# Hybrid SSD and mLSTM block with a grouped mixture of experts

A Trainium2 kernel in Tile, and a series of changes to it. Each change is traced through the code, then its result is given.

The kernel runs an SSD and mLSTM mixer over 2048 tokens in blocks of 512, then routes each token to two of 32 experts and writes normalised rows to `out`. In `moe`, indirect DMAs gather an expert's token rows from `x1d` into `xgs`, TensorE turns them through the two `sc` slots of `ps_s`, and each fp32 operand is split into a high and a low part for the matmuls. Each expert has a first tile of 128 rows and, where `ns[i] > 2`, a second tile inside conditional blocks. The letters of `HEAD`, `ORDER` and `LAST` give the sequence of steps for iterations 0, 1 to 30 and 31, traced under `tc.manual_schedule()`. Semaphores follow from the tracked reads and writes of tiles, and a tile waits for a slot of its tag at its first write.

## The inputs

The reference program's inputs, by name, type and shape:

~~~text
x: float32 [1, 2048, 1024]
norm1_w: float32 [1, 1024]
w_in: float32 [1, 1024, 6688]
ssd_conv_w: float32 [1, 4, 1536]
ssd_conv_b: float32 [1, 1536]
ssd_dt_bias: float32 [1, 16]
ssd_a_log: float32 [1, 16]
ssd_d: float32 [1, 16]
ssd_norm_w: float32 [1, 1024]
ml_conv_w: float32 [1, 4, 2048]
ml_conv_b: float32 [1, 2048]
ml_i_bias: float32 [1, 8]
ml_f_bias: float32 [1, 8]
ml_norm_w: float32 [1, 1024]
w_out: float32 [1, 2048, 1024]
norm2_w: float32 [1, 1024]
router_g_w: float32 [1, 1024, 4]
router_g_b: float32 [1, 4]
router_e_w: float32 [1, 1024, 32]
router_e_b: float32 [1, 32]
exp_w_gate: float32 [1, 32, 1024, 512]
exp_w_up: float32 [1, 32, 1024, 512]
exp_w_down: float32 [1, 32, 512, 1024]
norm_f_w: float32 [1024]
~~~

## The kernel

This version passes the check below. Parts that the changes do not touch are left out, as marked.

~~~python
from contextlib import ExitStack
from itertools import chain, islice
import concourse.bass as bass
import concourse.tile as tile
from concourse import mybir
from concourse._compat import with_exitstack
F32 = mybir.dt.float32
F32R = mybir.dt.float32r
I32 = mybir.dt.int32
U32 = mybir.dt.uint32
AF = mybir.ActivationFunctionType
OP = mybir.AluOpType
PSUM = bass.MemoryType.PSUM
DRAM = bass.MemoryType.DRAM
D = 1024
S = 2048
T = 512
NB = S // T
L = 128
NC = T // L
KD = D // 128
SH = 16
MH = 8
NE = 32
ASIDE = (4, 5, 6, 7, 24, 25, 26, 27)
NG = 4
NL = NE + NG
GE = NE // NG
FE = 512
EPS = 1e-6
NEG = -1e30
Z0, X0, B0, DT0, Q0, K0, V0, O0, I0 = 0, 1024, 2048, 2560, 2576, 3600, 4624, 5648, 6672
KSCALE = 128 ** -0.5
RAW, WK = 6, 14
ENGS = (mybir.EngineType.PE, mybir.EngineType.Activation, mybir.EngineType.DVE, mybir.EngineType.Pool)
ORDER = '.A.EB.HKC..r.Xa..D.b.dYePFzsg..Qm'
HEAD = 'AEB......TCaS.r...D.bdYeF'
LAST = 'HKd.e.PgQ..tA..B..C....uayDhkbpdKlejfgv+owxq'
NQ = 4
FIRST, START = 6, 8
WB = 5
def bc(ap, shape):
    return ap.to_broadcast(shape)
@with_exitstack
def hybrid_block_kernel(ctx, tc, x, norm1_w, w_in, ssd_conv_w, ssd_conv_b, ssd_dt_bias, ssd_a_log,
# ... lines 46 to 49 left out
    V, A, G, PE = nc.vector, nc.scalar, nc.gpsimd, nc.tensor
    dbg = dbg or {}
    consts = ctx.enter_context(tc.tile_pool(name="consts", bufs=1))
    dram = ctx.enter_context(tc.tile_pool(name="dram", bufs=1, space=DRAM))
    x1d = dram.tile([S, D], F32, name="x1d")
    accd = dram.tile([S, D], F32, name="accd")
    rx, mx = ExitStack(), ExitStack()
    rt = rx.enter_context(tc.tile_pool(name="rt", bufs=1, side="right"))
    ps_s = ctx.enter_context(tc.tile_pool(name="ps_s", bufs=2, space=PSUM))
    ps_y = ctx.enter_context(tc.tile_pool(name="ps_y", bufs=2, space=PSUM))
    pers = mx.enter_context(tc.tile_pool(name="pers", bufs=1))
    hp = mx.enter_context(tc.tile_pool(name="hp", bufs=2))
    ring = mx.enter_context(tc.tile_pool(name="ring", bufs=6))
    blk = mx.enter_context(tc.tile_pool(name="blk", bufs=1))
    gcol = mx.enter_context(tc.tile_pool(name="gcol", bufs=2))
    wp = mx.enter_context(tc.tile_pool(name="wp", bufs=2))
    tmp = mx.enter_context(tc.tile_pool(name="tmp", bufs=2))
    ps_acc = mx.enter_context(tc.tile_pool(name="ps_acc", bufs=4, space=PSUM))
    def sc(shape, name):
        return ps_s.tile(shape, F32, name=name, tag="sc")
    def x_load(b):
        xt = []
        for i in range(4):
            if i % 2 == 0:
                xi = ring.tile([128, 2, D], F32, name="xi", tag="ring")
            nc.sync.dma_start(xi[:, i % 2, :], x[b * T + i * 128:b * T + i * 128 + 128, :])
            xt.append(xi[:, i % 2, :])
        return xt
    x0 = x_load(0)
    it = tmp.tile([128, 128], I32, name="it", tag="ta")
    G.iota(it, pattern=[[1, 128]], base=0, channel_multiplier=-1)
    ident = consts.tile([128, 128], F32, name="ident")
    V.tensor_scalar(ident, it, 0.0, None, op0=OP.is_equal)
    tri = pers.tile([128, 128], F32, name="tri")
    V.tensor_scalar(tri, it, 0.0, None, op0=OP.is_ge)
    neg = pers.tile([128, 128], F32, name="neg")
    V.tensor_scalar(neg, tri, 1.0, -NEG, op0=OP.subtract, op1=OP.mult)
    ones = consts.tile([128, 128], F32, name="ones")
    V.memset(ones, 1.0)
    selA = pers.tile([128, 24], F32R, name="selA")
    V.tensor_tensor(selA[:, 0:16], ident[:, 0:16], ident[:, 32:48], op=OP.add)
    V.tensor_tensor(selA[:, 16:24], ident[:, 64:72], ident[:, 96:104], op=OP.add)
    selB = pers.tile([128, 8], F32R, name="selB")
    V.tensor_tensor(selB, ident[:, 0:8], ident[:, 32:40], op=OP.add)
    tris = consts.tile([128, 128], F32, name="tris")
    V.tensor_scalar(tris, it, 0.0, None, op0=OP.is_gt)
    eio = consts.tile([128, NE], F32, name="eio")
    G.iota(eio, pattern=[[1, NE]], base=0, channel_multiplier=0, allow_small_or_imprecise_dtypes=True)
    gio = consts.tile([128, NE], F32, name="gio")
    G.iota(gio, pattern=[[1, NG], [0, NE // NG]], base=0, channel_multiplier=0,
           allow_small_or_imprecise_dtypes=True)
    tio = consts.tile([128, S // 128], F32, name="tio")
    G.iota(tio, pattern=[[128, S // 128]], base=0, channel_multiplier=1, allow_small_or_imprecise_dtypes=True)
    lst = dram.tile([NL * S, 8], I32, name="lst")
    ohs = consts.tile([128, NL], F32, name="ohs")
    V.memset(ohs, 0.0)
    eti = consts.tile([128, 2, NE], I32, name="eti")
    etf = consts.tile([128, 2, 3, NE], F32, name="etf")
    enz = consts.tile([128, 4, 3, 8], I32, name="enz")
    slz = consts.tile([128, 4, 3], I32, name="slz")
    cnt = consts.tile([1, 2 * NL + 2], I32, name="cnt")
    pcol = consts.tile([128, 172], F32, name="pcol")
    gb = pers.tile([128, 32], F32, name="gb")
    coef = pers.tile([128, 24], F32, name="coef")
    dco = pers.tile([128, SH], F32, name="dco")
    wg = pers.tile([128, KD, 64], F32R, name="wg")
    selg = pers.tile([64, 32], F32, name="selg")
    V.tensor_tensor(selg, ident[0:64, 0:32], ident[0:64, 32:64], op=OP.add)
    wr = consts.tile([128, KD, 36], F32, name="wr")
    rb = consts.tile([128, 36], F32, name="rb")
    CW_S, CW_M, CB_S, CB_M, N1, NS, NM, N2 = 0, 48, 112, 124, 140, 148, 156, 164
    if True:
        rows = tmp.tile([128, 2, 128], F32, name="rows", tag="th", bufs=3)
        V.memset(rows, 0.0)
        def prow(at, src, n):
            r, j = at % 124, at // 124
            G.dma_start(rows[r:r + n, j, :], src)
# ... lines 127 to 140 left out
        def brow(dst, src):
            nc.sync.dma_start(dst, src.to_broadcast([128, src.shape[1]]))
# ... lines 143 to 150 left out
        wgr = tmp.tile([128, KD, 32], F32, name="wgr", tag="cacc")
# ... lines 152 to 165 left out
    def rsqrt_steps(pool, o, v, n, pool_engine=False):
        s = pool.tile([128, n], I32, name="rs_i", tag="rs_i", bufs=2)
# ... lines 168 to 170 left out
        t = pool.tile([128, n], F32, name="rs_t", tag="rs_t", bufs=2)
# ... lines 172 to 186 left out
    def rsqrt(pool, o, v, n):
        for _ in rsqrt_steps(pool, o, v, n):
            pass
    hist = pers.tile([128, 28, 3], F32, name="hist")
    G.memset(hist, 0.0)
    st = pers.tile([128, 2, T], F32, name="st")
    G.memset(st, 0.0)
    cst = pers.tile([128, MH, 129], F32, name="cst")
    G.memset(cst, 0.0)
    mlast = pers.tile([8, 1], F32, name="mlast")
    V.memset(mlast, NEG)
    zro = tmp.tile([128, T], F32, name="zro", tag="th", bufs=3)
    V.memset(zro, 0.0)
    br1 = pers.tile([128, T], F32R, name="br1")
    V.tensor_copy(br1, zro)
    br2 = pers.tile([128, T], F32R, name="br2")
    V.tensor_copy(br2, zro)
    def split(hi, lo, src, w=None):
        if w is None:
            A.copy(hi, src)
            V.tensor_tensor(lo, src, hi.bitcast(F32), op=OP.subtract)
        else:
            A.activation(hi, src, AF.Copy, scale=w)
            V.scalar_tensor_tensor(lo, src, w, hi.bitcast(F32), op0=OP.mult, op1=OP.subtract)
    loads = []
    def wpieces(w, r0, nk, c0, scale=None):
        for kp in range(nk // 2):
            raw = wp.tile([128, 2, T], F32, name="raw", tag="raw")
            a = r0 + kp * 256
            loads.append(nc.sync.dma_start(raw, w[a:a + 256, c0:c0 + T].rearrange("(k p) c -> p k c", p=128)))
            for k in range(2):
                hi = wp.tile([128, T], F32R, name="whi", tag="whi", bufs=WB)
                lo = wp.tile([128, T], F32R, name="wlo", tag="wlo", bufs=WB)
# ... lines 220 to 222 left out
    def accs():
        return [ps_acc.tile([128, T], F32, name="acc", tag="acc") for _ in range(4)]
# ... lines 225 to 243 left out
    def conv(ps, ct, dest):
        n, cw, c, b = (12, CW_S, ct, CB_S + ct) if ct < 12 else (16, CW_M, ct - 12, CB_M + ct - 12)
        w = [pcol[:, cw + k * n + c:cw + k * n + c + 1] for k in range(4)]
        raw = tmp.tile([128, T + 3], F32, name="craw", tag="craw", bufs=4)
# ... lines 248 to 255 left out
        t = tmp.tile([128, T], F32, name="cth", tag="th", bufs=3)
# ... lines 257 to 264 left out
    def spaced(steps, first, every=1):
        for _ in range(first):
            yield
        for _ in steps:
            for _ in range(every):
                yield
    def whole(steps):
        for _ in steps:
            pass
    def h_prep(xt, hs):
        ssq = gcol.tile([128, 4, 2], F32, name="ssq")
        sst = gcol.tile([128, 4], F32, name="sst")
        rst = gcol.tile([128, 4], F32, name="rst")
        two = [[hp.tile([128, 4, T], F32R, name=n, tag=n) for n in ("hh", "hl")] for q in range(2)]
        hs += [[t[:, k % 4, :] for t in two[k // 4]] for k in range(KD)]
        for i in range(4):
            junk = tmp.tile([128, T], F32, name="junk", tag="th", bufs=3)
# ... lines 282 to 299 left out
    def gates1(hs, to):
        gp = ps_y.tile([64, T], F32, name="gp", tag="py")
# ... lines 302 to 306 left out
        gs = tmp.tile([64, T], F32, name="gs", tag="cacc")
# ... lines 308 to 312 left out
        gg = gcol.tile([128, NC, 32], F32, name="gg")
        V.tensor_tensor(gg, gt, bc(gb[:, None, :], [128, NC, 32]), op=OP.add)
        sa = rt.tile([128, NC, 24], F32, name="sa")
        V.tensor_copy(sa[:, :, 0:16], gg[:, :, 0:16])
        V.tensor_scalar(sa[:, :, 16:24], gg[:, :, 24:32], -1.0, None, op0=OP.mult)
        sy = rt.tile([128, NC, 24], F32, name="sy")
        V.scalar_tensor_tensor(sy, sa, -1.0, sa, op0=OP.mult, op1=OP.max)
        A.activation(sy, sy, AF.Exp, scale=-1.0)
        sd = rt.tile([128, NC, 24], F32, name="sd")
# ... lines 322 to 325 left out
        sq = rt.tile([128, NC, 24], F32, name="sq")
# ... lines 327 to 331 left out
        dt = gcol.tile([128, NC, 24], F32, name="dt")
        V.scalar_tensor_tensor(dt, sq, 2.0, sa, op0=OP.mult, op1=OP.add)
        ad = gcol.tile([128, NC, 24], F32, name="ad")
        V.tensor_tensor(ad, dt, bc(coef[:, None, :], [128, NC, 24]), op=OP.mult)
        to += [gg, dt, ad]
    def gates2(gg, dt, ad, to):
# ... lines 338 to 342 left out
        cs = gcol.tile([128, 2, NC, 24], F32, name="cs")
        V.tensor_copy(cs.rearrange("p t c h -> p t (c h)"), cp)
        cum, tot = cs[:, 0], cs[:, 1]
        eacs = gcol.tile([128, NC, SH], F32, name="eacs")
        A.activation(eacs, cum[:, :, 0:16], AF.Exp)
        etot = gcol.tile([128, NC, SH], F32, name="etot")
        A.activation(etot, tot[:, :, 0:16], AF.Exp)
        dec = gcol.tile([128, NC, SH], F32, name="dec")
        V.tensor_tensor(dec, tot[:, :, 0:16], cum[:, :, 0:16], op=OP.subtract)
        A.activation(dec, dec, AF.Exp)
        vs = gcol.tile([128, NC, MH], F32, name="vs")
        V.tensor_tensor(vs, gg[:, :, 16:24], cum[:, :, 16:24], op=OP.subtract)
        def to_rows(src, n, name):
            r = sc([n, T], name)
            for c in range(NC):
                PE.transpose(r[:, c * L:c * L + L], src[:, c, :], ident)
            return r
        def split_rows(dst, at, n, src):
            A.copy(dst[at:at + n], src)
            V.tensor_tensor(dst[at + 32:at + 32 + n], src, dst[at:at + n].bitcast(F32), op=OP.subtract)
        split_rows(br1, 0, 16, to_rows(cum[:, :, 0:16], 16, "ra"))
        yield
        lf = tmp.tile([8, T], F32, name="lf", tag="cacc")
        A.copy(lf, to_rows(ad[:, :, 16:24], 8, "rl"))
        mr = tmp.tile([8, T + 1], F32, name="mr", tag="craw", bufs=4)
# ... lines 368 to 371 left out
        ur = tmp.tile([8, T], F32, name="ur", tag="cacc")
        V.tensor_tensor(ur, to_rows(cum[:, :, 16:24], 8, "rf"), mr[:, 1:], op=OP.subtract)
        ir = tmp.tile([8, T], F32, name="ir", tag="cacc")
# ... lines 375 to 383 left out
        enm = gcol.tile([128, NC, MH], F32, name="enm")
# ... lines 385 to 387 left out
    def base():
        for t in range(2):
            raw = tmp.tile([128, NE, 8], I32, name="eraw", tag="th", bufs=3)
            after(nc.sync.dma_start(raw, lst[0:NE * S, :].rearrange("(e s) w -> s e w", s=S)[t * 128:t * 128 + 128]),
                  scat)
            V.tensor_copy(etf[:, t, 0, :], raw[:, :, 0])
            for v in range(2):
                V.tensor_copy(etf[:, t, 1 + v, :], raw.bitcast(F32)[:, :, 3 + v])
    def route_half(n, x1, r, alloc):
        if n == 0:
            r["s2"] = rt.tile([128, 4, 2], F32, name="s2")
            r["l0"] = rt.tile([128, 4, 36], F32, name="l0")
        pl = ps_y.tile([128, 4, 36], F32, name="pl", tag="py")
        prev = None
        for i in range(5):
            if i < 4:
                junk = alloc([128, T], F32, name="junk", tag="th", bufs=3)
                A.activation(junk, x1[:, i, n * T:n * T + T], AF.Square, accum_out=r["s2"][:, i, n:n + 1])
                tp = sc([128, 4, 128], "tr")
                for k in range(4):
                    PE.transpose(tp[:, k, :], x1[:, i, (4 * n + k) * 128:(4 * n + k) * 128 + 128], ident)
                xT = alloc([128, 4, 128], F32, name="xT", tag="m", bufs=3)
                A.copy(xT, tp)
            if prev is not None:
                for k in range(4):
                    PE.matmul(pl[:, i - 1, :], prev[:, k, :], wr[:, 4 * n + k, :], start=k == 0, stop=k == 3)
            prev = xT
            yield
        if n == 0:
            V.tensor_copy(r["l0"], pl)
        else:
            V.tensor_tensor(r["l0"], r["l0"], pl, op=OP.add)
    def route(b, r, alloc=None):
        sq = rt.tile([128, 4], F32, name="rsq")
        lg = rt.tile([128, 4, 40], F32, name="lg")
        V.memset(lg[:, :, 36:40], NEG)
        r2 = rt.tile([128, 4], F32, name="r2")
# ... lines 425 to 429 left out
        mx8 = rt.tile([128, 4, 8], F32, name="mx8")
        ix8 = rt.tile([128, 4, 8], U32, name="ix8")
# ... lines 432 to 434 left out
        gi = rt.tile([128, 4], F32, name="gi")
        V.tensor_copy(gi, ix8[:, :, 0])
        ge = rt.tile([128, 4, 4], F32, name="ge")
        V.tensor_tensor(ge, lg[:, :, 32:36], bc(mx8[:, :, 0:1], [128, 4, 4]), op=OP.subtract)
        A.activation(ge, ge, AF.Exp)
        pg = rt.tile([128, 4], F32, name="pg")
        V.tensor_reduce(pg, ge, axis=mybir.AxisListType.X, op=OP.add)
        V.reciprocal(pg, pg)
        em = rt.tile([128, 4, NE], F32, name="em", tag="em")
# ... lines 444 to 449 left out
        ei = rt.tile([128, 4, 3], F32, name="ei")
        V.tensor_copy(ei[:, :, 0:2], ix8[:, :, 0:2])
        V.tensor_scalar(ei[:, :, 2], gi, float(NE), None, op0=OP.add)
        gt = rt.tile([128, 4, 2], F32, name="gates")
        ex = rt.tile([128, 4], F32, name="ex")
        V.tensor_tensor(ex, mx8[:, :, 1], mx8[:, :, 0], op=OP.subtract)
        lexp = A.activation(ex, ex, AF.Exp)
        sm = rt.tile([128, 4], F32, name="sm")
# ... lines 458 to 461 left out
        if alloc:
            r["gr"] = rt.tile([128, 4, 2], F32, name="gr")
            V.tensor_tensor(r["gr"], gt, bc(r2[:, :, None], [128, 4, 2]), op=OP.mult)
        oh = rt.tile([128, 2, 4, NE], F32, name="oh")
# ... lines 466 to 468 left out
        ob = rt.tile([128, 4, NL], F32, name="ob", tag="em")
# ... lines 470 to 472 left out
        pre = rt.tile([128, 5, NL], F32, name="pre")
# ... lines 474 to 481 left out
        rk = rt.tile([128, 4, 3], F32, name="rk")
# ... lines 483 to 504 left out
        sl = slz if alloc else rt.tile([128, 4, 3], I32, name="sl")
        V.scalar_tensor_tensor(sl, ei, float(S), rk, op0=OP.mult, op1=OP.add)
        tk = tio[:, 4 * b:4 * b + 4]
        en = enz if alloc else rt.tile([128, 4, 3, 8], I32, name="ent")
# ... lines 509 to 531 left out
    def enlist(en, sl, i, n):
        d = G.indirect_dma_start(out=lst, out_offset=bass.IndirectOffsetOnAxis(ap=sl[:, i, n:n + 1], axis=0),
                                 in_=en[:, i, n, :], in_offset=None)
        for o in scat[1:]:
            tc.declare_no_dep(d.ins, o.ins, reason="other entries")
        after(d, scat[:1])
        scat.append(d)
    def stores(o, t0, x1):
        for i in range(4):
            with tc.issue_after(loads[-1].ins):
                nc.sync.dma_start(o[t0 + i * 128:t0 + i * 128 + 128, :], x1[i] if isinstance(x1, list) else x1[:, i, :])
            yield
# ... lines 544 to 551 left out
    def routed(b, x1, rs):
        yield from route_half(1, x1, rs, tmp.tile)
        _, en, sl = route(b, rs)
        todo.extend((en, sl, i, n) for i in range(4) for n in range(3))
    def after(d, ds):
        for o in ds:
            tc.add_manual_dep(d.ins, o.ins.name, mybir.DependencyInfo(
                mybir.DependencyClass.Sync, mybir.DependencyReason.DATA), reason="the lists")
    scat, todo = [], []
    def moe(x1, x1s, rs):
        me = ExitStack()
        wr_ = me.enter_context(tc.tile_pool(name="m_raw", bufs=RAW, reuse_waits="tile"))
        wk = me.enter_context(tc.tile_pool(name="m_w", bufs=WK, reuse_waits="tile"))
        pa = me.enter_context(tc.tile_pool(name="m_pa", bufs=4, space=PSUM, reuse_waits="tile"))
        seq = list(range(NE))
        lows = []
        def piece(raw):
            hi = wk.tile([128, 2, T], F32R, name="hi", tag="hi")
            lo = wk.tile([128, 2, T], F32R, name="lo", tag="lo")
# ... lines 571 to 577 left out
        def load(w, e, r, c):
            raw = wr_.tile([128, 2, T], F32, name="mraw", tag="mraw")
            w = w[e] if isinstance(e, int) else w[bass.ds(e, 1)].rearrange("o r c -> (o r) c")
            loads.append(nc.sync.dma_start(raw, w[r:r + 256, c:c + T].rearrange("(k p) c -> p k c", p=128)))
            return raw
        def up_loads(e):
            for kp in range(KD // 2):
                for w in (exp_w_gate, exp_w_up):
                    yield load(w, e, kp * 256, 0)
        def down_loads(e):
            for n in range(2):
                for fp in range(2):
                    yield load(exp_w_down, e, fp * 256, n * T)
        def up_pieces(e):
            return map(piece, up_loads(e))
        def down_pieces(e):
            return map(piece, down_loads(e))
        def stream():
            yield from up_loads(seq[0])
            for i, e in enumerate(seq):
                if i == NE - 2:
                    yield from down_loads(e)
                    yield from up_loads(seq[i + 1])
                    continue
                if i + 1 < NE:
                    yield from up_loads(seq[i + 1])
                yield from down_loads(e)
        ahead, raws, rest = [], [], stream()
        def begin(n):
            raws.extend(islice(rest, n))
        def feed(n):
            n = max(n, 0)
            begin(max(n - len(raws), 0))
            ahead.extend(map(piece, raws[:n]))
            del raws[:n]
        def pull(n):
            feed(n - len(ahead))
            w = ahead[:n]
            del ahead[:n]
            return w
        xgs = [me.enter_context(tc.tile_pool(name="m_g%d" % t, bufs=1, reuse_waits="tile")).tile([128, D], F32, name="xg%d" % t)
               for t in range(2)]
        for t in xgs:
            G.memset(t, 0.0)
        with tc.tile_pool(name="m_r", bufs=2, side="right", reuse_waits="tile") as mr:
            whole(route_half(1, x1, rs, mr.tile))
            whole(stores(x1d, S - T, x1s))
            rs["tk"] = mr.tile([128, 4], F32, name="tk", bufs=1)
            V.tensor_scalar(rs["tk"], tio[:, S // 128 - 4:], float(S), None, op0=OP.subtract)
            rs["rank"] = mr.tile([128, 2 * 128], F32, name="rank", bufs=1)
            G.iota(rs["rank"], pattern=[[1, 2 * 128]], base=0, channel_multiplier=0,
                   allow_small_or_imprecise_dtypes=True)
            last, en, sl = route(nblk - 1, rs, mr.tile)
        with tc.issue_after(last[1].ins):
            feed(FIRST)
        rx.close()
        mp = me.enter_context(tc.tile_pool(name="m_x", bufs=2, reuse_waits="tile"))
        nf = mp.tile([128, D], F32, name="nf", bufs=1)
        nc.sync.dma_start(nf, norm_f_w.to_broadcast([128, D]))
        pvs = [mp.tile([128, D], F32, name="pv%d" % t, bufs=1) for t in range(2)]
        fs = [mp.tile([128, D], F32, name="f%d" % t, bufs=1) for t in range(2)]
        pas = [[pa.tile([128, T], F32, name="%s%d" % (n, t), bufs=1) for n in ("pg", "pu")] for t in range(2)]
        pys = [ps_y.tile([128, T], F32, name="pyd%d" % t, tag="py") for t in range(2)]
        def gather(dst, src, at):
            return G.indirect_dma_start(out=dst, out_offset=None, in_=src,
                                        in_offset=bass.IndirectOffsetOnAxis(ap=at, axis=0),
                                        bounds_check=S - 1, oob_is_err=False)
        def pair(n, name):
            return [mp.tile([128, n, 128], F32R, name=name + p) for p in "hl"]
        def turned(src, q):
            p = sc([128, 4, 128], "mt")
            for k in range(4):
                PE.transpose(p[:, k, :], src[:, (4 * q + k) * 128:(4 * q + k) * 128 + 128], ident)
            return p
        def turn_split(dst, q, p):
            split(dst[0][:, 4 * q:4 * q + 4, :], dst[1][:, 4 * q:4 * q + 4, :], p)
        def turn(dst, src):
            for q in range(dst[0].shape[1] // 4):
                turn_split(dst, q, turned(src, q))
        def entry(at):
            en = mp.tile([128, 8], I32, name="en", bufs=10)
            after(nc.sync.dma_start(en, lst[at, :]), scat)
            return en[:, 0:1], en.bitcast(F32)[:, 3:4], en.bitcast(F32)[:, 4:5]
        def passes(p, x, k, w, first, last):
            for n, (a, ww) in enumerate(((x[0], w[0]), (x[1], w[0]), (x[0], w[1]))):
                PE.matmul(p, a[:, k, :], ww, start=first and n == 0, stop=last and n == 2)
        def up(t, x, w, k0):
            for i, ww in enumerate(w):
                k = k0 + i // 2
                passes(pas[t][i % 2], x, k, ww, k == 0, k == KD - 1)
        def both(p, x, k, w, first, last):
            one = [(p, x[0][:, k, :], w[0]), (p[0:64], x[0][:, k, 0:64], w[1])]
            for n, (o, a, ww) in enumerate(one[::-1] if last else one):
                PE.matmul(o, a, ww, start=first and n == 0, stop=last and n == 1)
        def up_half(x, w, k0):
            for i, ww in enumerate(w):
                k = k0 + i // 2
                both(pas[1][i % 2], x, k, ww, k == 0, k == KD - 1)
        def act_half(h, en, eng):
            rs, gr = en[1][0:64], en[2][0:64]
            u = mp.tile([64, T], F32, name="u", bufs=1)
            pg, pu = pas[1]
            A.copy(h[0:64], pg[64:128])
            A.activation(u, pu[64:128], AF.Copy, scale=gr)
            V.tensor_tensor(h[0:64], pg[0:64], h[0:64], op=OP.add)
            V.scalar_tensor_tensor(u, pu[0:64], gr, u, op0=OP.mult, op1=OP.add)
            A.activation(h[0:64], h[0:64], AF.Silu, scale=rs)
            eng.tensor_tensor(h[0:64], u, h[0:64], op=OP.mult)
        def turn_half(dst, src, n):
            p = sc([128, n, 64], "mt")
            for k in range(n):
                PE.transpose(p[:, k, :], src[0:64, k * 128:k * 128 + 128], ident[0:64, 0:64])
            split(dst[0][:, :, 0:64], dst[0][:, :, 64:128], p)
        def down_half(h, w, n, g=None):
            for f, ww in enumerate(w):
                both(pys[n], h, f, ww, f == 0, f == 3)
            pv = pvs[1][0:64, n * T:n * T + T]
            A.copy(pv, pys[n][64:128])
            if g is not None:
                V.tensor_tensor(pv, pv, g[0:64, n * T:n * T + T], op=OP.add)
            V.tensor_tensor(pv, pys[n][0:64], pv, op=OP.add)
        def act(t, h, en):
            A.activation(h, pas[t][0], AF.Silu, scale=en[1])
            V.scalar_tensor_tensor(h, pas[t][1], en[2], h, op0=OP.mult, op1=OP.mult)
        def down(t, h, w, n, g=None):
            for f, ww in enumerate(w):
                passes(pys[n], h, f, ww, f == 0, f == 3)
            pv = pvs[t][:, n * T:n * T + T]
            if g is not None:
                V.tensor_tensor(pv, pys[n], g[:, n * T:n * T + T], op=OP.add)
            elif n == 0:
                A.copy(pv, pys[n])
            else:
                V.tensor_copy(pv, pys[n])
        def square(f, sq):
            o = mp.tile([128, D], F32, name="o", bufs=1)
            A.activation(o, f, AF.Square, accum_out=sq)
        def norm(r, sq, pool_engine=True):
            n = sq.shape[1]
            v = mp.tile([128, n], F32, name="v%d" % n)
            V.tensor_scalar(v, sq, 1.0 / D, EPS, op0=OP.mult, op1=OP.add)
            whole(rsqrt_steps(mp, r, v, n, pool_engine))
        def add(t, en):
            return G.indirect_dma_start(out=accd, out_offset=bass.IndirectOffsetOnAxis(ap=en[0], axis=0),
                                        in_=pvs[t], in_offset=None, bounds_check=S - 1, oob_is_err=False,
                                        compute_op=OP.add)
        puts, ends = [], []
        def apart(d, ds):
            for o in ds:
                tc.declare_no_dep(d.ins, o.ins, reason="rows of other tokens")
        def puti(i, t):
            d = add(t, ens[i][t])
            apart(d, [o for j, o in puts if j == i or j // GE != i // GE])
            apart(d, [o for j, o in ends if j != i // GE])
            puts.append((i, d))
        def pull_up():
            u = pull(4)
            return [p[k] for i in range(0, 4, 2) for k in range(2) for p in u[i:i + 2]]
        def pull_down():
            return [p for u in pull(2) for p in u]
        order = ExitStack()
        order.enter_context(tc.manual_schedule())
        ens, ns, xs, hs, ht = {}, {}, {}, {}, {}
        def entries(i):
            e = seq[i]
            ens[i] = [(eti[:, t, e:e + 1], etf[:, t, 1, e:e + 1], etf[:, t, 2, e:e + 1]) for t in range(2)]
            ns[i] = nc.values_load(cnt[0:1, seq[i]:seq[i] + 1], engines=ENGS, min_val=0, max_val=S // 64)
        def fetch(i):
            d = gather(xgs[0], x1d, eti[:, 0, seq[i]:seq[i] + 1])
            if i:
                fetch1(i)
            return d
        def fetch1(i):
            with tc.If(ns[i] > 2):
                gather(xgs[1], x1d, ens[i][1][0])
        d = fetch(0)
        for n, f in enumerate(lows[:4]):
            low = f()
            if n > 1:
                after(low, [d])
        xs[0] = [pair(KD, "x") for t in range(2)]
        turn(xs[0][0], xgs[0])
        sq = mp.tile([128, 2], F32, name="sq", bufs=1)
        V.memset(sq, 1.0)
# ... lines 762 to 768 left out
        entries(0)
        fetch1(0)
        entries(1)
        with tc.If(ns[0] > 2):
            with tc.If(ns[0] < 4) as c:
                turn_half(xs[0][1], xgs[1], KD)
            with c.Else():
                turn(xs[0][1], xgs[1])
# ... lines 777 to 780 left out
        r = mp.tile([128, 2], F32, name="r", bufs=1)
        fen = {}
        def group_rows(g, q):
            for t in range(2):
                fen[t] = mp.tile([128, 8], I32, name="fen%d" % t, bufs=2)
                at = (NE + g) * S + (2 * q + t) * 128
                after(nc.sync.dma_start(fen[t], lst[at:at + 128, :]), scat)
            with tc.If(ngs[g] > 2 * q):
                for t in range(2):
                    d = gather(fs[t], accd, fen[t][:, 0:1])
                    apart(d, [o for j, o in puts if j // GE != g])
                    ends.append((g, d))
        def group_norm(g, q):
            with tc.If(ngs[g] > 2 * q):
                for t in range(2):
                    square(fs[t], sq[:, t:t + 1])
                norm(r, sq)
        def scale_rows(o, f, r):
            V.scalar_tensor_tensor(o, f, r, nf, op0=OP.mult, op1=OP.mult)
        def to_out(f, at):
            return G.indirect_dma_start(out=out, out_offset=bass.IndirectOffsetOnAxis(ap=at, axis=0),
                                        in_=f, in_offset=None, bounds_check=S - 1, oob_is_err=False)
        def group_out(g, q):
            with tc.If(ngs[g] > 2 * q):
                for t in range(2):
                    scale_rows(fs[t], fs[t], r[:, t:t + 1])
                    d = to_out(fs[t], fen[t][:, 0:1])
                    apart(d, outs)
                    outs.append(d)
        outs, ngs = [], {}
        def group(i):
            return (i - 2) // GE - 1, (i - 2) % GE
        def group_count(i):
            g, q = group(i)
            if q == 0:
                ngs[g] = nc.values_load(cnt[0:1, NL + NE + g:NL + NE + g + 1], engines=ENGS, min_val=0,
                                        max_val=S // 128)
            group_rows(g, q)
        gl, NW = NG - 1, 2 * NQ - 2
        sql, rl = (mp.tile([128, 2 * NQ], F32, name=n, bufs=1) for n in ("sql", "rl"))
        enl = mp.tile([128, 2 * NQ, 8], I32, name="enl", bufs=1)
        fl, gt = [], []
        def last_entries():
            at = (NE + gl) * S
            after(nc.sync.dma_start(enl, lst[at:at + 2 * NQ * 128, :].rearrange("(t p) w -> p t w", p=128)), scat)
        def last_gather(dst, at):
            d = gather(dst, accd, at)
            apart(d, [o for j, o in puts if j // GE != gl])
        def last_rows():
            for t in range(2):
                fl.append(fs[t])
                last_gather(fl[t], enl[:, t, 0:1])
        def last_rows2():
            assert next(rest, None) is None
            for t in range(2, 2 * NQ - 2):
                fl.append(wr_.tile([128, D], F32, name="mraw", tag="mraw"))
                last_gather(fl[t], enl[:, t, 0:1])
            for t in range(2):
                gt.append(xgs[t])
                last_gather(gt[t], ens[NE - 1][t][0])
        def last_squares(*ts):
            for t in ts:
                square(fl[t], sql[:, t:t + 1])
                if t < NW:
                    (V if t < 4 else G).tensor_tensor(fl[t], fl[t], nf, op=OP.mult)
        def last_norm():
            n = len(fl)
            norm(rl[:, 0:n], sql[:, 0:n], False)
# ... lines 849 to 870 left out
        def second(f):
            with tc.If(ns[NE - 1] > 2):
                f(1)
        def expert_out():
            def out_rows(t):
                scale_rows(gt[t], pvs[t], r[:, t:t + 1])
                d = to_out(gt[t], ens[NE - 1][t][0])
                apart(d, outs)
                outs.append(d)
            norm(r, sq, False)
            out_rows(0)
            second(out_rows)
        def parts(i):
            j = i - 1
            late, cur = i > 0, i < NE
            if i + 1 < NE:
                xs[i + 1] = [pair(KD, "x") for t in range(2)]
            w, wd = [], []
            fin = 0 <= group(i)[0] < NG - 1 and group(i)[1] < NQ
            rows = (lambda t: gt[t]) if j == NE - 1 else lambda t: None
            def whole_or_half(k, full, half):
                with tc.If(ns[k] > 2):
                    with tc.If(ns[k] < 4) as c:
                        half()
                    with c.Else():
                        full()
            def upper(t, q):
                if t == 0:
                    w[:] = pull_up()
                    up(0, xs[i][0], w, q)
                else:
                    whole_or_half(i, lambda: up(1, xs[i][1], w, q), lambda: up_half(xs[i][1], w, q))
            def act1():
                whole_or_half(i, lambda: act(1, hs[i][1], ens[i][1]), lambda: act_half(hs[i][1], ens[i][1], V if i == NE - 1 else G))
            def turn_h():
                ht[j] = [pair(4, "h") for t in range(2)]
                turn(ht[j][0], hs[j][0])
            def act0():
                hs[i] = [mp.tile([128, T], F32, name="h") for t in range(2)]
                act(0, hs[i][0], ens[i][0])
            def turn_x():
                turn(xs[i + 1][0], xgs[0])
            ps = []
            def split_x():
                for q, p in enumerate(ps):
                    turn_split(xs[i + 1][0], q, p)
            def downer(n):
                wd.extend(pull_down())
                down(0, ht[j][0], wd[4 * n:], n, rows(0))
            def down_second():
                def full():
                    for n in range(2):
                        down(1, ht[j][1], wd[4 * n:4 * n + 4], n, rows(1))
                def half():
                    for n in range(2):
                        down_half(ht[j][1], wd[4 * n:4 * n + 4], n, rows(1))
                whole_or_half(j, full, half)
            def put1():
                with tc.If(ns[j] > 2):
                    puti(j, 1)
            return dict(
                E=(i + 2 < NE, lambda: entries(i + 2)), F=(i + 2 < NE, lambda: fetch(i + 2)),
                A=(cur, lambda: upper(0, 0)), B=(cur, lambda: upper(1, 0)), C=(cur, lambda: upper(0, KD // 2)),
                D=(cur, lambda: upper(1, KD // 2)), b=(cur, act1), a=(cur, act0), X=(i + 1 < NE, turn_x),
                T=(True, lambda: ps.extend(turned(xgs[0], q) for q in range(2))), S=(True, split_x),
                Y=(i + 1 < NE, lambda: whole_or_half(i + 1, lambda: turn(xs[i + 1][1], xgs[1]),
                                                     lambda: turn_half(xs[i + 1][1], xgs[1], KD))),
                H=(late, turn_h), K=(late, lambda: whole_or_half(j, lambda: turn(ht[j][1], hs[j][1]),
                                                               lambda: turn_half(ht[j][1], hs[j][1], 4))),
                d=(late, lambda: downer(0)), e=(late, lambda: downer(1)), g=(late, down_second),
                P=(late, lambda: puti(j, 0)), Q=(late, put1), r=(fin, lambda: group_count(i)),
                s=(fin, lambda: group_norm(*group(i))), m=(fin, lambda: group_out(*group(i))), z=(1 < i < 6, lambda: enlist(en, sl, i - 2, 2)), t=(True, last_rows), u=(True, last_rows2),
                y=(True, lambda: last_squares(0, 1)), k=(True, lambda: last_squares(2)),
                p=(True, lambda: last_squares(3)), l=(True, lambda: last_squares(4, 5)),
                j=(True, lambda: square(pvs[0], sq[:, 0:1])),
                f=(True, last_norm), v=(True, lambda: last_out((0, 1))), w=(True, lambda: last_out((2, 3))),
                x=(True, lambda: last_out((4, 5))), o=(True, last_more), q=(True, expert_out))
        held = 0
        for i in range(NE):
            acts = parts(i)
# ... lines 951 to 954 left out
            for c in ORDER if 0 < i < NE - 1 else LAST if i else HEAD:
                if c == ".":
                    feed(min(1, WK - len(ahead) - held))
                    continue
                if c == "h":
                    acts["H"], acts = end["H"], dict(end, D=acts["D"], b=acts["b"])
                    c = "H"
                if c == "+":
                    second(lambda t: square(pvs[t], sq[:, t:t + 1]))
                    continue
                ok, f = acts[c]
                if ok:
                    f()
                    held += {"A": 4, "C": 4, "d": 2, "e": 2, "B": -4, "D": -4, "g": -4}.get(c, 0)
        order.close()
        more_flag = nc.values_load(cnt[0:1, 2 * NL + 1:2 * NL + 2], min_val=0, max_val=S // 128 + 2 * NQ)
        with tc.If(more_flag > 2 * NQ):
# ... lines 972 to 974 left out
            for t in range(2):
                G.indirect_dma_start(out=accd, out_offset=bass.IndirectOffsetOnAxis(ap=ens[NE - 1][t][0], axis=0),
                                     in_=pvs[t], in_offset=None, bounds_check=S - 1, oob_is_err=False)
            for e in range(NE):
                nt = nc.values_load(cnt[0:1, NL + e:NL + e + 1], min_val=0, max_val=S // 128)
                with tc.If(nt > 2):
                    wu = list(up_pieces(e))
                    wu = [p[k] for i in range(0, KD, 2) for k in range(2) for p in wu[i:i + 2]]
                    wd = [p for u in down_pieces(e) for p in u]
                    with tc.For_i(2, nt, 1) as t:
                        at = entry(bass.ds(t * 128 + e * S, 128))
                        gather(xgs[0], x1d, at[0])
                        x, h, hp = pair(KD, "x"), mp.tile([128, T], F32, name="h"), pair(4, "h")
                        turn(x, xgs[0])
                        up(0, x, wu, 0)
                        act(0, h, at)
                        turn(hp, h)
                        for n in range(2):
                            down(0, hp, wd[4 * n:4 * n + 4], n)
                        add(0, at)
            with tc.For_i(0, S // 128, 1) as t:
                nc.sync.dma_start(fs[0], accd[bass.ds(t * 128, 128), :])
                square(fs[0], sq[:, 0:1])
# ... lines 998 to 1006 left out
    for b in range(nblk):
        t0 = b * T
        dt, cum, eacs, etot, dec, vs, enm = gate
        def hsrc(k, hs=hs):
            return hs[k]
        acc = product("c", w_in, 0, KD, B0, hsrc, N1, side)
# ... lines 1013 to 1015 left out
        for j in range(4):
            g = j % 2
            if j < 2:
                t = tmp.tile([128, T], F32, name="bt", tag="m", bufs=3)
                bt.append(t)
            else:
                t = blk.tile([128, T], F32, name="ct%d" % g)
                ct.append(t)
            conv(acc[j], 8 + j, t)
        def bc_turn():
            for g in range(2):
# ... lines 1027 to 1029 left out
                t = blk.tile([128, NC, 128], F32, name="bn%d" % g)
# ... lines 1031 to 1037 left out
                t = blk.tile([128, NC, L], F32, name="cbm%d" % g)
# ... lines 1039 to 1041 left out
        def ssd_x(g, side=iter(())):
            acc = product("c", w_in, 0, KD, X0 + g * T, hsrc, N1, side)
            whole(side)
            xs = ring.tile([128, NC, T], F32, name="xs", tag="ring")
            for j in range(4):
                xc = tmp.tile([128, T], F32, name="xc", tag="m", bufs=3)
# ... lines 1048 to 1053 left out
        def v64(ap):
            return ap.rearrange("p (h d) -> p h d", d=64)
        def h64(ap):
            return bc(ap[:, :, None], [128, 8, 64])
        def ssd_scan(g, xs):
            hg = slice(8 * g, 8 * g + 8)
            for half in range(2):
                py = [ps_y.tile([128, T], F32, name="py", tag="py") for _ in range(2)]
                xd = []
                for ci in range(2):
                    c = 2 * half + ci
                    t = tmp.tile([128, T], F32, name="xd", tag="ta")
                    G.tensor_tensor(v64(t), v64(xs[:, c, :]), h64(dt[:, c, hg]), op=OP.mult)
                    xd.append(t)
                for q in range(4):
                    ar = sc([128, 2, 2, L], "ar")
                    sg = tmp.tile([128, 2, 2, L], F32, name="sg", tag="sg")
# ... lines 1071 to 1079 left out
                    m = tmp.tile([128, 2, 2, L], F32, name="m", tag="m", bufs=3)
# ... lines 1081 to 1087 left out
                for ci in range(2):
                    c = 2 * half + ci
                    xe = tmp.tile([128, T], F32, name="xe", tag="tb")
# ... lines 1091 to 1096 left out
                    y = tmp.tile([128, T], F32, name="y", tag="tb")
# ... lines 1098 to 1102 left out
        def transposed(src, nw, to):
            mh = ring.tile([128, 4, T], F32R, name="mh", tag="ring")
            ml = ring.tile([128, 4, T], F32R, name="ml", tag="ring")
# ... lines 1106 to 1115 left out
        x1 = rt.tile([128, 4, D], F32, name="x1")
        def out_quarter(u, mh, ml, halves=(0, 1), side=iter(())):
            for n in halves:
                acc = product("t", w_out, u * T, 4, n * T, lambda k: (mh[:, k], ml[:, k]), side=side)
                for i in range(4):
                    xo = x1[:, i, n * T:n * T + T]
                    V.tensor_tensor(xo, xo, acc[i], op=OP.add)
        def ssd_gate(g, xs):
            acc = product("t", w_in, 0, KD, Z0 + g * T, hsrc, N1)
            sy2 = gcol.tile([128, 4], F32, name="sy2")
            for i in range(4):
                t = tmp.tile([128, T], F32, name="zt", tag="th", bufs=3)
                A.activation(t, acc[i], AF.Tanh, scale=0.5)
                z = tmp.tile([128, T], F32, name="zz", tag="cacc")
# ... lines 1130 to 1133 left out
            ry = gcol.tile([128, 4], F32, name="ry")
            rsqrt(gcol, ry, sy2, 4)
            for i in range(4):
                V.tensor_scalar(xs[:, i, :], xs[:, i, :], ry[:, i:i + 1], None, op0=OP.mult)
        def ssd_turn(g, xs, m):
            return transposed(lambda c, j: xs[:, c, j * 128:j * 128 + 128], NS + 4 * g, m)
        def ml_qk(c0, ct0, u, side=iter(())):
            dst = ring.tile([128, 4, T], F32, name="qk", tag="ring")
            acc = product("c", w_in, 0, KD, c0 + u * T, hsrc, N1, side)
            whole(side)
            for j in range(4):
                conv(acc[j], ct0 + 4 * u + j, dst[:, j])
            return dst
        def ml_v(u):
            v = ring.tile([128, NC, 4, 129], F32, name="v", tag="ring")
            G.memset(v[:, :, :, 128:129], 1.0)
            acc = product("t", w_in, 0, KD, V0 + u * T, hsrc, N1)
            for i in range(4):
                A.copy(v[:, i, :, 0:128], acc[i].rearrange("p (j d) -> p j d", d=128))
            return v
        def ml_scan(u, q, k, v):
            for j in range(4):
# ... lines 1156 to 1158 left out
                sg = tmp.tile([128, NC, L], F32, name="msg", tag="sg")
# ... lines 1160 to 1166 left out
                m = tmp.tile([128, NC, L], F32, name="mm", tag="m", bufs=3)
# ... lines 1168 to 1171 left out
                cc = tmp.tile([128, NC], F32, name="cc", tag="cc")
# ... lines 1173 to 1176 left out
                kn = tmp.tile([128, NC, 128], F32, name="kn", tag="ta")
                A.copy(kn, tk)
                vw = tmp.tile([128, NC, 129], F32, name="vw", tag="tb")
                V.scalar_tensor_tensor(vw, v[:, :, j, :], KSCALE, bc(sg[:, :, L - 1:L], [128, NC, 129]),
                                       op0=OP.mult, op1=OP.mult)
                for c in range(NC):
                    s = slice(c * L, c * L + L)
                    if c % 2 == 0:
                        pn = ps_y.tile([128, 2, 129], F32, name="pn", tag="py")
# ... lines 1186 to 1192 left out
            dn = gcol.tile([128, NC, 4], F32, name="dn")
# ... lines 1194 to 1197 left out
            mv = gcol.tile([128, NC, 4, 2], F32, name="mv")
            for c in range(NC):
                for j in range(4):
                    s6 = gcol.tile([128, 6], F32, name="s6", bufs=4)
                    V.bn_stats(s6, v[:, c, j, 0:128])
                    V.bn_aggr(mv[:, c, j, :], s6)
            va = gcol.tile([128, NC, 4], F32, name="va")
# ... lines 1205 to 1207 left out
            rs = gcol.tile([128, NC, 4], F32, name="rs")
# ... lines 1209 to 1214 left out
        def ml_gate(u, v, side=iter(())):
            acc = product("t", w_in, 0, KD, O0 + u * T, hsrc, N1, side)
            whole(side)
            for i in range(4):
                t = tmp.tile([128, T], F32, name="ot", tag="th", bufs=3)
# ... lines 1220 to 1222 left out
        def ml_out(u, v, m):
            return transposed(lambda c, j: v[:, c, j, 0:128], NM + 4 * u, m)
        if b == 0:
            pad = tmp.tile([128, 32, 8], I32, name="pad", tag="th", bufs=3)
# ... lines 1227 to 1267 left out
        if not more:
            x1s = [ring.tile([128, 2, D], F32, name="x1s", tag="ring") for i in range(2)]
            x1s = [t[:, i] for t in x1s for i in range(2)]
            n2 = [tmp.tile([128, T], F32, name="n2", tag="cacc") for n in range(2)]
            def apart_scaled(n):
                for i in range(4):
                    V.tensor_tensor(x1s[i][:, n * T:n * T + T], x1[:, i, n * T:n * T + T], n2[n], op=OP.mult)
# ... lines 1275 to 1292 left out
_INS = ["x", "norm1_w", "w_in", "ssd_conv_w", "ssd_conv_b", "ssd_dt_bias", "ssd_a_log", "ssd_d", "ssd_norm_w",
# ... lines 1294 to 1296 left out
def kernel(**inputs):
# ... lines 1298 to 1302 left out
    for name in _INS:
# ... lines 1304 to 1307 left out
        args.append(nc.dram_tensor(f"in_{name}_dram", a.shape, mybir.dt.from_np(a.dtype), kind="ExternalInput").ap())
    args.append(nc.dram_tensor("out_0_dram", (S, D), F32, kind="ExternalOutput").ap())
# ... lines 1310 to 1314 left out
~~~

## The check

Each version is built for the chip and then run in the instruction-level simulator with its race detector on. The run must end, and the outputs must be finite and agree with the reference within bounds. A version can fail by a data race (a PSUM bank conflict among them), a semaphore race, a deadlock, NaN or inf, wrong values, a read of memory that it has not written, or a refusal by the build. The simulator fills memory that was never written with NaN and refuses most reads of bytes that still belong to an earlier tile. Tile gives a tile its slot at its first write; tiles of one tag take their slots in the order in which the code first writes them, while other ready work may be reordered; a deadlock over slots is found when the kernel is built.

## Change 1, to the kernel above

This one passes the check and is taken as given; a later change starts from it.

~~~diff
--- before.py
+++ after.py
@@ -33,9 +33,9 @@
 KSCALE = 128 ** -0.5
 RAW, WK = 6, 14
 ENGS = (mybir.EngineType.PE, mybir.EngineType.Activation, mybir.EngineType.DVE, mybir.EngineType.Pool)
-ORDER = '.A.EB.HKC..r.Xa..D.b.dYePFzsg..Qm'
-HEAD = 'AEB......TCaS.r...D.bdYeF'
-LAST = 'HKd.e.PgQ..tA..B..C....uayDhkbpdKlejfgv+owxq'
+ORDER = '.A.E.H.cG.r.Xa...nbPFzs...Qm'
+HEAD = 'AEB......TCaS.r...D.bGF'
+LAST = 'HKd.Ze.PgQ..tA..B..C....uayDhkbpdKlejfgv+owxq'
 NQ = 4
 FIRST, START = 6, 8
 WB = 5
@@ -615,10 +615,6 @@
             w = ahead[:n]
             del ahead[:n]
             return w
-        xgs = [me.enter_context(tc.tile_pool(name="m_g%d" % t, bufs=1, reuse_waits="tile")).tile([128, D], F32, name="xg%d" % t)
-               for t in range(2)]
-        for t in xgs:
-            G.memset(t, 0.0)
         with tc.tile_pool(name="m_r", bufs=2, side="right", reuse_waits="tile") as mr:
             whole(route_half(1, x1, rs, mr.tile))
             whole(stores(x1d, S - T, x1s))
@@ -628,12 +624,13 @@
             G.iota(rs["rank"], pattern=[[1, 2 * 128]], base=0, channel_multiplier=0,
                    allow_small_or_imprecise_dtypes=True)
             last, en, sl = route(nblk - 1, rs, mr.tile)
-        with tc.issue_after(last[1].ins):
+        with tc.issue_after(last[0].ins), tc.issue_after(last[1].ins):
             feed(FIRST)
         rx.close()
         mp = me.enter_context(tc.tile_pool(name="m_x", bufs=2, reuse_waits="tile"))
         nf = mp.tile([128, D], F32, name="nf", bufs=1)
         nc.sync.dma_start(nf, norm_f_w.to_broadcast([128, D]))
+        xgs = [mp.tile([128, D], F32, name="xg%d" % t, bufs=1) for t in range(2)]
         pvs = [mp.tile([128, D], F32, name="pv%d" % t, bufs=1) for t in range(2)]
         fs = [mp.tile([128, D], F32, name="f%d" % t, bufs=1) for t in range(2)]
         pas = [[pa.tile([128, T], F32, name="%s%d" % (n, t), bufs=1) for n in ("pg", "pu")] for t in range(2)]
@@ -743,10 +740,7 @@
             ens[i] = [(eti[:, t, e:e + 1], etf[:, t, 1, e:e + 1], etf[:, t, 2, e:e + 1]) for t in range(2)]
             ns[i] = nc.values_load(cnt[0:1, seq[i]:seq[i] + 1], engines=ENGS, min_val=0, max_val=S // 64)
         def fetch(i):
-            d = gather(xgs[0], x1d, eti[:, 0, seq[i]:seq[i] + 1])
-            if i:
-                fetch1(i)
-            return d
+            return gather(xgs[0], x1d, eti[:, 0, seq[i]:seq[i] + 1])
         def fetch1(i):
             with tc.If(ns[i] > 2):
                 gather(xgs[1], x1d, ens[i][1][0])
@@ -900,13 +894,56 @@
                     up(0, xs[i][0], w, q)
                 else:
                     whole_or_half(i, lambda: up(1, xs[i][1], w, q), lambda: up_half(xs[i][1], w, q))
+            def branch(k, two, one):
+                with tc.If(ns[k] > 2) as c2:
+                    with tc.If(ns[k] < 4) as c:
+                        two(True)
+                    with c.Else():
+                        two(False)
+                with c2.Else():
+                    one()
+            def uppers():
+                w2 = pull_up()
+                def one():
+                    up(0, xs[i][0], w2, KD // 2)
+                def two(half):
+                    if half:
+                        turn_half(xs[i][1], xgs[1], KD)
+                    else:
+                        turn(xs[i][1], xgs[1])
+                    one()
+                    for q, ww in ((0, w), (KD // 2, w2)):
+                        if half:
+                            up_half(xs[i][1], ww, q)
+                        else:
+                            up(1, xs[i][1], ww, q)
+                branch(i, two, one)
+            def downers():
+                wd.extend(pull_down())
+                wd.extend(pull_down())
+                def one():
+                    for n in range(2):
+                        down(0, ht[j][0], wd[4 * n:4 * n + 4], n)
+                def two(half):
+                    if half:
+                        turn_half(ht[j][1], hs[j][1], 4)
+                    else:
+                        turn(ht[j][1], hs[j][1])
+                    one()
+                    for n in range(2):
+                        if half:
+                            down_half(ht[j][1], wd[4 * n:4 * n + 4], n)
+                        else:
+                            down(1, ht[j][1], wd[4 * n:4 * n + 4], n)
+                branch(j, two, one)
             def act1():
+                hs[i].append(mp.tile([128, T], F32, name="h"))
                 whole_or_half(i, lambda: act(1, hs[i][1], ens[i][1]), lambda: act_half(hs[i][1], ens[i][1], V if i == NE - 1 else G))
             def turn_h():
                 ht[j] = [pair(4, "h") for t in range(2)]
                 turn(ht[j][0], hs[j][0])
             def act0():
-                hs[i] = [mp.tile([128, T], F32, name="h") for t in range(2)]
+                hs[i] = [mp.tile([128, T], F32, name="h")]
                 act(0, hs[i][0], ens[i][0])
             def turn_x():
                 turn(xs[i + 1][0], xgs[0])
@@ -933,8 +970,9 @@
                 A=(cur, lambda: upper(0, 0)), B=(cur, lambda: upper(1, 0)), C=(cur, lambda: upper(0, KD // 2)),
                 D=(cur, lambda: upper(1, KD // 2)), b=(cur, act1), a=(cur, act0), X=(i + 1 < NE, turn_x),
                 T=(True, lambda: ps.extend(turned(xgs[0], q) for q in range(2))), S=(True, split_x),
-                Y=(i + 1 < NE, lambda: whole_or_half(i + 1, lambda: turn(xs[i + 1][1], xgs[1]),
-                                                     lambda: turn_half(xs[i + 1][1], xgs[1], KD))),
+                Z=(cur, lambda: whole_or_half(i, lambda: turn(xs[i][1], xgs[1]),
+                                              lambda: turn_half(xs[i][1], xgs[1], KD))),
+                c=(cur, uppers), n=(late, downers), G=(i + 1 < NE, lambda: fetch1(i + 1)),
                 H=(late, turn_h), K=(late, lambda: whole_or_half(j, lambda: turn(ht[j][1], hs[j][1]),
                                                                lambda: turn_half(ht[j][1], hs[j][1], 4))),
                 d=(late, lambda: downer(0)), e=(late, lambda: downer(1)), g=(late, down_second),
@@ -965,7 +1003,7 @@
                 ok, f = acts[c]
                 if ok:
                     f()
-                    held += {"A": 4, "C": 4, "d": 2, "e": 2, "B": -4, "D": -4, "g": -4}.get(c, 0)
+                    held += {"A": 4, "c": -4, "C": 4, "d": 2, "e": 2, "B": -4, "D": -4, "g": -4}.get(c, 0)
         order.close()
         more_flag = nc.values_load(cnt[0:1, 2 * NL + 1:2 * NL + 2], min_val=0, max_val=S // 128 + 2 * NQ)
         with tc.If(more_flag > 2 * NQ):
~~~

## Change 2, on top of change 1

This one passes the check and is taken as given; later changes start from it.

~~~diff
--- before.py
+++ after.py
@@ -615,6 +615,10 @@
             w = ahead[:n]
             del ahead[:n]
             return w
+        xgs = [me.enter_context(tc.tile_pool(name="m_g%d" % t, bufs=1, reuse_waits="tile")).tile([128, D], F32, name="xg%d" % t)
+               for t in range(2)]
+        for t in xgs:
+            G.memset(t, 0.0)
         with tc.tile_pool(name="m_r", bufs=2, side="right", reuse_waits="tile") as mr:
             whole(route_half(1, x1, rs, mr.tile))
             whole(stores(x1d, S - T, x1s))
@@ -624,13 +628,12 @@
             G.iota(rs["rank"], pattern=[[1, 2 * 128]], base=0, channel_multiplier=0,
                    allow_small_or_imprecise_dtypes=True)
             last, en, sl = route(nblk - 1, rs, mr.tile)
-        with tc.issue_after(last[0].ins), tc.issue_after(last[1].ins):
+        with tc.issue_after(last[1].ins):
             feed(FIRST)
         rx.close()
         mp = me.enter_context(tc.tile_pool(name="m_x", bufs=2, reuse_waits="tile"))
         nf = mp.tile([128, D], F32, name="nf", bufs=1)
         nc.sync.dma_start(nf, norm_f_w.to_broadcast([128, D]))
-        xgs = [mp.tile([128, D], F32, name="xg%d" % t, bufs=1) for t in range(2)]
         pvs = [mp.tile([128, D], F32, name="pv%d" % t, bufs=1) for t in range(2)]
         fs = [mp.tile([128, D], F32, name="f%d" % t, bufs=1) for t in range(2)]
         pas = [[pa.tile([128, T], F32, name="%s%d" % (n, t), bufs=1) for n in ("pg", "pu")] for t in range(2)]
~~~

## Change 3, on top of change 2

~~~diff
--- before.py
+++ after.py
@@ -33,8 +33,8 @@
 KSCALE = 128 ** -0.5
 RAW, WK = 6, 14
 ENGS = (mybir.EngineType.PE, mybir.EngineType.Activation, mybir.EngineType.DVE, mybir.EngineType.Pool)
-ORDER = '.A.E.H.cG.r.Xa...nbPFzs...Qm'
-HEAD = 'AEB......TCaS.r...D.bGF'
+ORDER = '.A.E.H.cG.r.Xab...nPFzs...Qm'
+HEAD = 'AE......TcGaSbr....nF'
 LAST = 'HKd.Ze.PgQ..tA..B..C....uayDhkbpdKlejfgv+owxq'
 NQ = 4
 FIRST, START = 6, 8
@@ -766,11 +766,6 @@
         entries(0)
         fetch1(0)
         entries(1)
-        with tc.If(ns[0] > 2):
-            with tc.If(ns[0] < 4) as c:
-                turn_half(xs[0][1], xgs[1], KD)
-            with c.Else():
-                turn(xs[0][1], xgs[1])
         fetch(1)
         V.memset(sq, 1.0)
         for t in pvs[1:] + fs:
@@ -940,13 +935,12 @@
                             down(1, ht[j][1], wd[4 * n:4 * n + 4], n)
                 branch(j, two, one)
             def act1():
-                hs[i].append(mp.tile([128, T], F32, name="h"))
                 whole_or_half(i, lambda: act(1, hs[i][1], ens[i][1]), lambda: act_half(hs[i][1], ens[i][1], V if i == NE - 1 else G))
             def turn_h():
                 ht[j] = [pair(4, "h") for t in range(2)]
                 turn(ht[j][0], hs[j][0])
             def act0():
-                hs[i] = [mp.tile([128, T], F32, name="h")]
+                hs[i] = [mp.tile([128, T], F32, name="h") for t in range(2)]
                 act(0, hs[i][0], ens[i][0])
             def turn_x():
                 turn(xs[i + 1][0], xgs[0])
~~~

`HEAD` now uses `c` in place of `B`, `C` and `D`, the turn of `xs[0][1]` before the loop is removed, `b` precedes `n` in `ORDER`, and `act0` creates both `h` tiles. Two things are to be checked: whether `uppers` can obtain an `sc` slot between `T` and `S`, and whether `act1` can obtain an `h` slot before `downers` reads `hs[j][1]`.

`ps_s` has two `sc` slots. In `HEAD`, `T` fills both through `turned(xgs[0], q) for q in range(2)`, and both stay held until `S` reads them in `turn_split`. Between the two letters stands `c`. At i = 0 `uppers` traces a conditional block whose arms call `turn_half` or `turn`, and each needs an `sc` slot. The block is scheduled as one unit, so it needs the slot whatever `ns[0]` will be.

`S` cannot go first. It writes `xs[1][0]`, and tags `xh` and `xl` have two slots each. One belongs to `xs[0][0]`, last read by `one()` inside the block; the other goes to `xs[0][1]`, first written inside the block. The block waits for `sc`, both `sc` tiles wait for `S`, and `S` waits for the block: a deadlock.

Tag `h` also has two slots. At i = 1, `hs[0][1]` and `hs[1][0]` hold them when `b` writes `hs[1][1]`, while `n`, the reader that frees `hs[0][1]`, follows `b`. If the order of the letters is kept, this is a second fault, but it lies one iteration later, so the `sc` circle in `HEAD` is met first.

Verdict: it deadlocks.

Result: the version deadlocked.

~~~text
DeadlockException: Deadlock detected!
Tile mt_18578 (needed by I-18576, BassTileConditionalBlock from kernel.py::896) is waiting for a slot of tag 'sc' of pool 'ps_s' (bufs=2); all of that tag's slots are held by mt_18566, mt_18571.
Tile mraw_18858 (needed by I-18859, InstDMACopy from kernel.py::581) is waiting for a slot of tag 'mraw' (without tag= or offset=, a tile's tag is its name) of pool 'm_raw' (bufs=6); all of that tag's slots are held by mraw_18778, mraw_18784, mraw_18790, mraw_18796, mraw_18809, mraw_18839.
If the tiles on a line above must be live at the same time, raise bufs= for their tag or give some of them another tag.
  line 1345, in kernel: with tile.TileContext(nc) as tc:
~~~

## Change 4, on top of change 2

~~~diff
--- before.py
+++ after.py
@@ -33,8 +33,8 @@
 KSCALE = 128 ** -0.5
 RAW, WK = 6, 14
 ENGS = (mybir.EngineType.PE, mybir.EngineType.Activation, mybir.EngineType.DVE, mybir.EngineType.Pool)
-ORDER = '.A.E.H.cG.r.Xa...nbPFzs...Qm'
-HEAD = 'AEB......TCaS.r...D.bGF'
+ORDER = '.A.E.H.cG.r.Xab...nPFzs...Qm'
+HEAD = 'AE......TcGaSbr....nF'
 LAST = 'HKd.Ze.PgQ..tA..B..C....uayDhkbpdKlejfgv+owxq'
 NQ = 4
 FIRST, START = 6, 8
@@ -940,13 +940,12 @@
                             down(1, ht[j][1], wd[4 * n:4 * n + 4], n)
                 branch(j, two, one)
             def act1():
-                hs[i].append(mp.tile([128, T], F32, name="h"))
                 whole_or_half(i, lambda: act(1, hs[i][1], ens[i][1]), lambda: act_half(hs[i][1], ens[i][1], V if i == NE - 1 else G))
             def turn_h():
                 ht[j] = [pair(4, "h") for t in range(2)]
                 turn(ht[j][0], hs[j][0])
             def act0():
-                hs[i] = [mp.tile([128, T], F32, name="h")]
+                hs[i] = [mp.tile([128, T], F32, name="h") for t in range(2)]
                 act(0, hs[i][0], ens[i][0])
             def turn_x():
                 turn(xs[i + 1][0], xgs[0])
~~~

`HEAD` now uses `c` in place of `B`, `C` and `D` while the earlier turn of `xs[0][1]` stays, `b` precedes `n` in `ORDER`, and `act0` creates both `h` tiles. Two things are to be checked: whether the slot of `hs[j][1]` is free when `act1` first writes `hs[i][1]`, and whether a `ps_s` slot is free for the turns in `uppers` while `ps` is live.

Tag `h` of `mp` has two slots. At i = 1, `H` finishes with `hs[0][0]`, `a` gives its slot to `hs[1][0]`, and `hs[0][1]` keeps the other until `downers` turns it at `n`. `ORDER` now has `b` ahead of `n` under `tc.manual_schedule()`, so the first write of `hs[1][1]` waits for a reader placed after it. That is a fault if the order is kept, but it lies in iteration 1.

`HEAD` comes first, at i = 0. Its `T` puts two `turned` tiles in `ps`, which fills both `sc` slots of `ps_s`; `S` is their only reader. `c` stands between, and `uppers` is a conditional block, scheduled whole, whose `turn_half` and `turn` arms each need an `sc` slot.

`S` cannot pass the block. It first writes `xs[1][0]`, and the two slots of tag `xh` are held by `xs[0][0]` and by `xs[0][1]`, turned before the loop. Both are still used inside the block, by `one()` and `up` or `up_half`. The block waits for `sc`, `sc` for `S`, and `S` for the block: the build deadlocks.

Verdict: it deadlocks.

Result: the version deadlocked.

~~~text
DeadlockException: Deadlock detected!
Tile mt_18605 (needed by I-18603, BassTileConditionalBlock from kernel.py::901) is waiting for a slot of tag 'sc' of pool 'ps_s' (bufs=2); all of that tag's slots are held by mt_18593, mt_18598.
Tile mraw_18885 (needed by I-18886, InstDMACopy from kernel.py::581) is waiting for a slot of tag 'mraw' (without tag= or offset=, a tile's tag is its name) of pool 'm_raw' (bufs=6); all of that tag's slots are held by mraw_18805, mraw_18811, mraw_18817, mraw_18823, mraw_18836, mraw_18866.
If the tiles on a line above must be live at the same time, raise bufs= for their tag or give some of them another tag.
  line 1350, in kernel: with tile.TileContext(nc) as tc:
~~~

## Change 5, on top of change 2

~~~diff
--- before.py
+++ after.py
@@ -743,7 +743,10 @@
             ens[i] = [(eti[:, t, e:e + 1], etf[:, t, 1, e:e + 1], etf[:, t, 2, e:e + 1]) for t in range(2)]
             ns[i] = nc.values_load(cnt[0:1, seq[i]:seq[i] + 1], engines=ENGS, min_val=0, max_val=S // 64)
         def fetch(i):
-            return gather(xgs[0], x1d, eti[:, 0, seq[i]:seq[i] + 1])
+            d = gather(xgs[0], x1d, eti[:, 0, seq[i]:seq[i] + 1])
+            if i:
+                fetch1(i)
+            return d
         def fetch1(i):
             with tc.If(ns[i] > 2):
                 gather(xgs[1], x1d, ens[i][1][0])
~~~

`fetch(i)` again calls `fetch1(i)` for nonzero `i` after gathering into `xgs[0]`, while the letter `G` still calls `fetch1(i + 1)`. Two things are to be checked: whether `entries` has filled `ens[i]` and `ns[i]` before each `fetch(i)`, and whether `xgs[1]` still holds the current expert's rows when `uppers` turns them.

`entries(1)` stands before `fetch(1)` ahead of the loop. In `HEAD` and in `ORDER`, `E` calls `entries(i + 2)` earlier in the iteration than `F` calls `fetch(i + 2)`. Each `ens[i]` and `ns[i]` that the new `fetch1(i)` reads is therefore filled, and this place holds.

There is one `xgs[1]` tile. In iteration i of `ORDER`, `G` runs `fetch1(i + 1)` and puts expert i + 1's second rows into it. `F` comes later in the same iteration and now runs `fetch1(i + 2)`, which gathers expert i + 2's rows over them when `ns[i + 2] > 2`. The next `c` is in iteration i + 1, where `uppers` turns `xgs[1]` for expert i + 1.

Take i = 0: `G` loads expert 1, `F` loads expert 2 over it, and at i = 1 `c` turns those rows into `xs[1][1]`. The accesses are ordered, so nothing races. Wherever two neighbouring experts, from expert 1 on, both exceed 128 rows, the first multiplies the other's tokens by its own weights, and `puti(j, 1)` adds the products to its own tokens in `accd`. The output values are wrong.

Verdict: it gives wrong values.

Result: the version gave wrong values.

~~~text
output 0 (1, 2048, 1024): relative error 3.048e-01 (under 2e-2 is asked for); farthest at (0, 1782, 455): 27.1489200592041 for -22.346847534179688
~~~

## Change 6, on top of change 2

~~~diff
--- before.py
+++ after.py
@@ -940,13 +940,12 @@
                             down(1, ht[j][1], wd[4 * n:4 * n + 4], n)
                 branch(j, two, one)
             def act1():
-                hs[i].append(mp.tile([128, T], F32, name="h"))
                 whole_or_half(i, lambda: act(1, hs[i][1], ens[i][1]), lambda: act_half(hs[i][1], ens[i][1], V if i == NE - 1 else G))
             def turn_h():
                 ht[j] = [pair(4, "h") for t in range(2)]
                 turn(ht[j][0], hs[j][0])
             def act0():
-                hs[i] = [mp.tile([128, T], F32, name="h")]
+                hs[i] = [mp.tile([128, T], F32, name="h") for t in range(2)]
                 act(0, hs[i][0], ens[i][0])
             def turn_x():
                 turn(xs[i + 1][0], xgs[0])
~~~

`act0` now creates both `h` tiles of expert `i` in one list, and `act1` no longer appends the second. Two things are to be checked: whether the slot that `hs[i][1]` takes is free of `hs[j][1]`'s readers at its first write, and whether `act1` writes `hs[i][1]` before any turn reads it in `HEAD`, `ORDER` and `LAST`.

Tag `h` of `mp` has two slots, and a tile takes one at its first write, not at the `mp.tile` call. The writes keep their places: `act0` writes `hs[i][0]` at `a`, `act1` writes `hs[i][1]` at `b`. At i = 1, `H` reads `hs[0][0]` for the last time and `a` takes its slot; `n` reads `hs[0][1]` for the last time and `b`, the next letter, takes its slot. The same pair repeats through i = 30. In `LAST`, `H` and `K` read both tiles of expert 30 before `a` and `b`. Two slots suffice throughout.

`b` of iteration i precedes the `n` of iteration i + 1 that turns `hs[i][1]`. For expert 30 the reader is the first `K` of `LAST`; for expert 31, `b` comes before the second `K`. Writer and reader test the same count: with `ns` equal to 3, `act_half` writes `h[0:64]` and `turn_half` reads `src[0:64]`; with 4 or more, `act` writes all 128 rows before `turn`. `a` builds the two-element list before `b` indexes it, so each read finds written rows.

Verdict: it passes the check.

Result: the version passed the check.
